# Ordering the reuse of the two u_sum staging halves on the scalar engine in the wide U phase (g >= WIDE)

A Trainium2 kernel in raw Bass, reviewed for correctness before it was run.

## The reference

~~~python
import math
import jax, jax.numpy as jnp
from jax import lax
import numpy as np
D_MODEL = 1024
BATCH = 1
SEQ = 256
DEPTH = 1
MOBA_HEADS = 8
MOBA_HEAD_DIM = 64
MOBA_WIDTH = MOBA_HEADS * MOBA_HEAD_DIM
MOBA_BLOCK = 256
MOBA_TOPK = 3
MOBA_QCHUNK = 16
HGRN_HEADS = 4
HGRN_EXPAND = 128
HGRN_HEAD_DIM = 128
HGRN_WIDTH = HGRN_HEADS * HGRN_EXPAND
HGRN_CHUNK = 64
IN_SIZES = (MOBA_WIDTH, MOBA_WIDTH, MOBA_WIDTH,
            HGRN_WIDTH, HGRN_WIDTH, HGRN_WIDTH, HGRN_WIDTH,
            D_MODEL, D_MODEL)
IN_COLS = sum(IN_SIZES)
PEER_HEADS = 8
PEER_NKEYS = 128
PEER_EXPERTS = PEER_NKEYS * PEER_NKEYS
PEER_KEY_DIM = 128
PEER_HALF = PEER_KEY_DIM // 2
PEER_TOPK = 16
PEER_TOKEN_CHUNK = 512
DEEPNORM_ALPHA = (2.0 * DEPTH) ** 0.25
DEEPNORM_BETA = (8.0 * DEPTH) ** -0.25
LN_EPS = 1e-5
RMS_EPS = 1e-6
kernel_name = "hybrid_moba_hgrn2_peer_deepnorm_adaln"
F32 = jnp.float32
def layer_norm(x, g, b):
    xf = x.astype(F32)
    mu = jnp.mean(xf, -1, keepdims=True)
    var = jnp.mean(jnp.square(xf - mu), -1, keepdims=True)
    y = (xf - mu) * lax.rsqrt(var + LN_EPS)
    return (y * g.astype(F32) + b.astype(F32)).astype(x.dtype)
def alibi_slopes(n_heads):
    return jnp.exp2(-8.0 * jnp.arange(1, n_heads + 1, dtype=F32) / n_heads)
def moba_attention(q, k, v):
    B, S, H, dh = q.shape
    BS = MOBA_BLOCK
    nb = -(-S // BS)
    s_pad = nb * BS
    pad = ((0, 0), (0, s_pad - S), (0, 0), (0, 0))
    q = jnp.pad(q, pad).transpose(0, 2, 1, 3) * (dh ** -0.5)
    k = jnp.pad(k, pad).transpose(0, 2, 1, 3)
    v = jnp.pad(v, pad).transpose(0, 2, 1, 3)
    kb = k.reshape(B, H, nb, BS, dh)
    vb = v.reshape(B, H, nb, BS, dh)
    kmean = jnp.mean(kb.astype(F32), axis=3)
    gate = jnp.einsum('bhsd,bhnd->bhsn', q.astype(F32), kmean)
    qblk = jnp.arange(s_pad) // BS
    past = jnp.arange(nb)[None, :] < qblk[:, None]
    gate = jnp.where(past, gate, -jnp.inf)
    topk = min(MOBA_TOPK, nb)
    gval, gidx = lax.top_k(gate, topk)
    gvalid = jnp.isfinite(gval)
    slopes = alibi_slopes(H)
    bi = jnp.arange(B)[:, None, None, None]
    hi = jnp.arange(H)[None, :, None, None]
    offs = jnp.arange(BS)
    QC = MOBA_QCHUNK
    n_q = s_pad // QC
    def chunk(ci):
        p = ci * QC
        qc = lax.dynamic_slice_in_dim(q, p, QC, axis=2)
        idx = lax.dynamic_slice_in_dim(gidx, p, QC, axis=2)
        val = lax.dynamic_slice_in_dim(gvalid, p, QC, axis=2)
        qpos = p + jnp.arange(QC)
        j = p // BS
        k_own = lax.dynamic_index_in_dim(kb, j, axis=2, keepdims=False)
        v_own = lax.dynamic_index_in_dim(vb, j, axis=2, keepdims=False)
        dist_own = (qpos[:, None] - (j * BS + offs)[None, :]).astype(F32)
        s_own = (jnp.einsum('bhqd,bhkd->bhqk', qc, k_own).astype(F32)
                 - slopes[None, :, None, None] * dist_own[None, None])
        s_own = jnp.where(dist_own[None, None] >= 0, s_own, -jnp.inf)
        k_sel = kb[bi, hi, idx]
        v_sel = vb[bi, hi, idx]
        kpos_sel = idx[..., None] * BS + offs
        dist_sel = (qpos[None, None, :, None, None] - kpos_sel).astype(F32)
        s_sel = (jnp.einsum('bhqd,bhqnkd->bhqnk', qc, k_sel).astype(F32)
                 - slopes[None, :, None, None, None] * dist_sel)
        s_sel = jnp.where(val[..., None], s_sel, -jnp.inf)
        scores = jnp.concatenate([s_own, s_sel.reshape(B, H, QC, topk * BS)], axis=-1)
        probs = jax.nn.softmax(scores, axis=-1).astype(v.dtype)
        p_own = probs[..., :BS]
        p_sel = probs[..., BS:].reshape(B, H, QC, topk, BS)
        return (jnp.einsum('bhqk,bhkd->bhqd', p_own, v_own)
                + jnp.einsum('bhqnk,bhqnkd->bhqd', p_sel, v_sel))
    out = lax.map(chunk, jnp.arange(n_q))
    out = out.transpose(1, 0, 3, 2, 4).reshape(B, s_pad, H, dh)[:, :S]
    return out.reshape(B, S, H * dh)
def hgrn2(q, f_logit, i, g, lb, norm_g):
    B, S, _ = q.shape
    H, dk, dv, C = HGRN_HEADS, HGRN_EXPAND, HGRN_HEAD_DIM, HGRN_CHUNK
    nC = S // C
    def heads(t, d):
        return t.astype(F32).reshape(B, nC, C, H, d).transpose(0, 3, 1, 2, 4)
    lbf = lb.astype(F32)
    f = lbf + (1.0 - lbf) * jax.nn.sigmoid(f_logit.astype(F32))
    qh = heads(jax.nn.silu(q.astype(F32)), dk)
    kh = heads(1.0 - f, dk)
    lfh = heads(jnp.log(f), dk)
    vh = heads(i, dv)
    b = jnp.cumsum(lfh, axis=3)
    b_last = b[:, :, :, -1:, :]
    b_ref = b[:, :, :, C // 2:C // 2 + 1, :]
    a = jnp.einsum('bhntd,bhnsd->bhnts', qh * jnp.exp(b - b_ref), kh * jnp.exp(b_ref - b))
    causal = jnp.tril(jnp.ones((C, C), dtype=bool))
    a = jnp.where(causal, a, 0.0)
    o_intra = jnp.einsum('bhnts,bhnsv->bhntv', a, vh)
    ds = jnp.einsum('bhnsd,bhnsv->nbhdv', kh * jnp.exp(b_last - b), vh)
    decay = jnp.exp(b_last[:, :, :, 0, :]).transpose(2, 0, 1, 3)
    def step(state, inp):
        d, dsc = inp
        return d[..., None] * state + dsc, state
    s0 = jnp.zeros((B, H, dk, dv), F32)
    _, s_prev = lax.scan(step, s0, (decay, ds))
    o_inter = jnp.einsum('bhntd,nbhdv->bhntv', qh * jnp.exp(b), s_prev)
    o = (o_intra + o_inter).transpose(0, 2, 3, 1, 4).reshape(B, S, H, dv)
    o = o * lax.rsqrt(jnp.mean(o * o, axis=-1, keepdims=True) + RMS_EPS)
    o = o.reshape(B, S, H * dv) * norm_g.astype(F32) * jax.nn.silu(g.astype(F32))
    return o.astype(q.dtype)
def peer(h, wq, subkeys, u_tab, v_tab):
    B, S, D = h.shape
    T = B * S
    tc = math.gcd(T, PEER_TOKEN_CHUNK)
    H, K, NK = PEER_HEADS, PEER_TOPK, PEER_NKEYS
    hf = h.reshape(T // tc, tc, D)
    def chunk(xc):
        q = (xc @ wq).astype(F32).reshape(tc, H, 2, PEER_HALF)
        s = jnp.einsum('thpd,hpnd->thpn', q, subkeys.astype(F32))
        sv, si = lax.top_k(s, K)
        cand = (sv[:, :, 0, :, None] + sv[:, :, 1, None, :]).reshape(tc, H, K * K)
        cidx = (si[:, :, 0, :, None] * NK + si[:, :, 1, None, :]).reshape(tc, H, K * K)
        best, pos = lax.top_k(cand, K)
        eidx = jnp.take_along_axis(cidx, pos, axis=-1)
        gates = jax.nn.softmax(best, axis=-1)
        u = u_tab[eidx]
        act = jax.nn.gelu(jnp.einsum('td,thkd->thk', xc, u).astype(F32), approximate=False)
        w = (gates * act).astype(xc.dtype)
        return jnp.einsum('thk,thkd->td', w, v_tab[eidx])
    return lax.map(chunk, hf).reshape(B, S, D)
def setup_inputs(seed: int = 0) -> dict:
    key = jax.random.key(seed)
    ks = jax.random.split(key, 20)
    D, L = D_MODEL, DEPTH
    n = jax.random.normal
    return {
        'x': n(ks[0], (BATCH, SEQ, D), F32),
        'c': n(ks[1], (BATCH, D), F32),
        'w_ada': n(ks[2], (L, D, 6 * D), F32) * (0.5 * D ** -0.5),
        'b_ada': n(ks[3], (L, 6 * D), F32) * 0.01,
        'w_in': n(ks[4], (L, D, IN_COLS), F32) * D ** -0.5,
        'w_branch_a': n(ks[5], (L, MOBA_WIDTH, D), F32) * (MOBA_WIDTH ** -0.5 * DEEPNORM_BETA),
        'w_branch_b': n(ks[6], (L, HGRN_WIDTH, D), F32) * (HGRN_WIDTH ** -0.5 * DEEPNORM_BETA),
        'w_out': n(ks[7], (L, D, D), F32) * (D ** -0.5 * DEEPNORM_BETA),
        'hgrn_lb': 1.0 + 0.1 * n(ks[8], (L + 1, HGRN_WIDTH), F32),
        'hgrn_norm_g': 1.0 + 0.01 * n(ks[9], (L, HGRN_WIDTH), F32),
        'ln1_g': 1.0 + 0.01 * n(ks[10], (L, D), F32),
        'ln1_b': 0.01 * n(ks[11], (L, D), F32),
        'peer_wq': n(ks[12], (L, D, PEER_HEADS * PEER_KEY_DIM), F32) * D ** -0.5,
        'peer_subkeys': n(ks[13], (L, PEER_HEADS, 2, PEER_NKEYS, PEER_HALF), F32) * PEER_HALF ** -0.5,
        'peer_u': n(ks[14], (L, PEER_EXPERTS, D), F32) * D ** -0.5,
        'peer_v': n(ks[15], (L, PEER_EXPERTS, D), F32) * DEEPNORM_BETA,
        'ln2_g': 1.0 + 0.01 * n(ks[16], (L, D), F32),
        'ln2_b': 0.01 * n(ks[17], (L, D), F32),
    }
def reference(x, c, w_ada, b_ada, w_in, w_branch_a, w_branch_b, w_out, hgrn_lb, hgrn_norm_g,
              ln1_g, ln1_b, peer_wq, peer_subkeys, peer_u, peer_v, ln2_g, ln2_b):
    B, S, D = x.shape
    lb_all = jnp.cumsum(jax.nn.softmax(hgrn_lb.astype(F32), axis=0), axis=0)
    split_at = [int(v) for v in np.cumsum(IN_SIZES)[:-1]]
    for l in range(DEPTH):
        ada = jax.nn.silu(c) @ w_ada[l] + b_ada[l]
        sh1, sc1, gt1, sh2, sc2, gt2 = jnp.split(ada[:, None, :], 6, axis=-1)
        h = x * (1.0 + sc1) + sh1
        proj = h @ w_in[l]
        qa, ka, va, hq, hf, hi, hg, ga, gb = jnp.split(proj, split_at, axis=-1)
        mh = (B, S, MOBA_HEADS, MOBA_HEAD_DIM)
        ya = moba_attention(qa.reshape(mh), ka.reshape(mh), va.reshape(mh))
        yb = hgrn2(hq, hf, hi, hg, lb_all[l], hgrn_norm_g[l])
        mixed = (jax.nn.sigmoid(ga) * (ya @ w_branch_a[l])
                 + jax.nn.sigmoid(gb) * (yb @ w_branch_b[l]))
        x = layer_norm(DEEPNORM_ALPHA * x + gt1 * (mixed @ w_out[l]), ln1_g[l], ln1_b[l])
        h2 = x * (1.0 + sc2) + sh2
        y = peer(h2, peer_wq[l], peer_subkeys[l], peer_u[l], peer_v[l])
        x = layer_norm(DEEPNORM_ALPHA * x + gt2 * y, ln2_g[l], ln2_b[l])
    return x
_drawn_inputs = setup_inputs
def setup_inputs(seed=0):
    import zlib
    import numpy as np
    out = dict(_drawn_inputs(seed))
    spreads = {}
    factors = {'b_ada': 5.304,
     'hgrn_lb': 23.841,
     'hgrn_norm_g': 200.0,
     'ln1_g': 66.909,
     'ln1_b': 66.349,
     'ln2_g': 194.414,
     'ln2_b': 188.271,
     'w_branch_a': 2.78}
    for name, (base, spread) in spreads.items():
        noise = np.random.default_rng([zlib.crc32(name.encode()), seed]).standard_normal(out[name].shape)
        drawn = base * np.exp(spread * noise) if base else spread * noise
        out[name] = __import__('jax').numpy.asarray(drawn.astype(out[name].dtype))
    for name, factor in factors.items():
        out[name] = (out[name] * factor).astype(out[name].dtype)
    return out
~~~

## The kernel before

This version failed with a data race:

~~~text
RaceCondition: Single-core race (core 0)
WRITE(u_sum_166) without proper synchronization with prior op READ(u_sum_166) which is Activation instruction #342, but this WRITE is only synchronized with Activation instructions through #339.
Prior Instruction I-2527 : ACT Activation wait:S[u_summed]>=1 out=[dt.float32@W_157_set+20480:[[32768, 128], [1, 256]]] in=[dt.float32@u_sum_166_set:[[512, 128], [1, 256]], 0, 1, 0] func=ActivationFunctionType.Gelu 
Current Instruction I-2532 : ACT Activation wait:S[piece_used]>=139 out=[dt.float32@u_sum_166_set:[[512, 128], [1, 256]]] in=[dt.float32@pw1_set+256:[[512, 128], [1, 256]], 0, 1, 0] func=ActivationFunctionType.Copy  update:S[u_half_copied]++1
~~~

Parts that the change does not touch are left out, as marked.

~~~python
from contextlib import ExitStack
import concourse.bass as bass
from concourse import mybir
P = 128
F32 = mybir.dt.float32
F32R = mybir.dt.float32r
U32 = mybir.dt.uint32
I32 = mybir.dt.int32
ALU = mybir.AluOpType
ACT = mybir.ActivationFunctionType
AX = mybir.AxisListType.X
T = 256
TT = T // P
D = 1024
KC = D // P
HEADS = 8
DH = 64
HG = 4
CH = 64
NCH = T // CH
NK = 128
PH = 8
TOPK = 16
ALPHA = 2.0 ** 0.25
LN_EPS = 1e-5
RMS_EPS = 1e-6
NEG = -3.0e38
FAR = 1.0e30
HF, HQ, HI, QA, KA, VA, HGATE, GA, GB = 0, 2, 4, 6, 8, 10, 12, 14, 18
BRANCH, WOUT, WQ, NA = 22, 26, 30, 34
NATURAL = set(range(HI, HI + 2)) | set(range(HGATE, HGATE + 2)) | set(range(VA, VA + 2)) | set(range(WOUT, WQ))
DVE_EVAC = set(range(HQ, HQ + 2)) | set(range(HGATE, HGATE + 2)) | set(range(BRANCH, WQ))
NG = NK // 2
RING = 4
FIRST = 6
FW = 256 * FIRST
UP = 2 * (NA - FIRST)
VP = UP + NK
SCORES_AFTER = (4, 8, 11, 14)
POOL_PIECES = 26
EXP_AFTER = (12, 36)
NORMAL_AT = 74
INDEX_AFTER = 38
OH = P // 4
OH_AT = [82 + 11 * n // 8 for n in range(OH)]
GA_U = OH_AT[0] // 2
WIDE = 40
ZERO = 256
ZERO_DMAS = 16
def taken(g):
    return sum(1 for p in OH_AT if p // 2 <= g)
ADA_W, ADA_SLOTS = 1024, 4
ADA_TILES = 3 * KC
CHUNK_SLOTS = 3
# ... lines 55 to 58 left out
ADDED = 2 * (WQ - FIRST) + 1
# ... lines 60 to 76 left out
def layer(nc, xT_d, x_d, c_d, ada1_d, w_ada_d, b_cols_d, b_ada_d, w1_d, ws_d, lb_d, norm_g_d, ln1_g_d, ln1_b_d, ln1_cols_d,
          keys_d, u_d, v_d, ln2_g_d, ln2_b_d, x1_d, gates_d, out_d):
    with ExitStack() as ctx:
# ... lines 80 to 82 left out
        def sem(name):
            return ctx.enter_context(nc.semaphore(name))
# ... lines 85 to 89 left out
        SM, AR = 16384, 17344
# ... lines 91 to 173 left out
        h2f = sb("h2f", AR + 20480, [KC, T])
        qpT = sb("qpT", AR + 20480, [PH, T])
        keys = sb("keys", AR + 27648, [PH, 2 * NK])
        R0 = AR + 32768
        s_cut = sb("s_cut", R0 + 256, [2, NK])
        cand = sb("cand", R0 + 512, [TOPK, TOPK])
        c_cut = sb("c_cut", R0 + 768, [TOPK * TOPK])
        eq = sb("eq", R0 + 1024, [2, TOPK, TOPK])
        top_v = sb("top_v", R0 + 1536, [2, TOPK])
        top_i = sb("top_i", R0 + 1568, [2, TOPK], U32)
        pos = sb("pos", R0 + 1632, [TOPK], U32)
        posf = sb("posf", R0 + 1680, [2, TOPK])
        best = [sb("best0", R0 + 1712, [PH, TOPK]), sb("best1", R0 + 2816, [PH, TOPK])]
        ij = [sb("ij0", R0 + 1840, [2, PH, TOPK]), sb("ij1", R0 + 2560, [2, PH, TOPK])]
        gate = [sb("gate0", AR + 126 * T, [PH, TOPK]), sb("gate1", R0 + 2432, [PH, TOPK])]
        place = sb("place", AR + 127 * T, [PH, TOPK], I32)
        place_f = sb("place_f", R0 + 2096, [PH, TOPK])
        zero = sb("zero", AR + 35328, [ZERO])
        W = sb("W", AR, [NK, T])
        oh_i = [sb(f"oh_i{k}", AR + 32768 + 1024 * k, [4, P]) for k in range(2)]
        oh_j = [sb(f"oh_j{k}", AR + 32768 + 1024 * k + 512, [4, P]) for k in range(2)]
        ws_hi = sb("ws_hi", AR + 32768, [RING, T], F32R)
        ws_lo = sb("ws_lo", AR + 33792, [RING, T], F32R)
        idx = sb("idx", AR + 34816, [3, P])
        g_row = sb("g_row", AR + 34816, [RING, P])
        u_sum = sb("u_sum", R0 + 2432, [2, T])
        assert base + 4 * (R0 + 2944) <= nc.sbuf_usable_end
        E0, E_ROWS = AR, 36
        x1_b = sb("x1_b", E0, [TT, D])
        gt2_b = sb("gt2_b", E0 + 2048, [D])
        ln2_g = sb("ln2_g", E0 + 3072, [D])
        ln2_b = sb("ln2_b", E0 + 4096, [D])
        z2 = sb("z2", E0 + 5120, [TT, D])
        ln1_g = sb("ln1_g", E0 + 7168, [D])
        ln1_b = sb("ln1_b", E0 + 8192, [D])
        ada2 = [sb(f"ada2_{s}", AR + 12288 + 1024 * s, [D]) for s in range(2)]
        gt2_acc = [sb(f"gt2_acc{s}", AR + 10240 + 1024 * s, [D]) for s in range(2)]
        def bank(name):
            return ctx.enter_context(nc.psum_tensor(name, [P, 512], F32))
        pw = [bank("pw0"), bank("pw1")]
        pv = [bank("pv0"), bank("pv1")]
        px = [bank("px0"), bank("px1"), bank("px2"), bank("px3")]
        p1 = [pw[1], pv[0], pv[1], px[1], px[2], px[3]]
        def x1_columns(t, k):
            bank = pv[0] if t == 1 and k in (2, 3) else px[2 * t + k // 4]
            return bank[:, (k % 4) * P:(k % 4 + 1) * P]
        def u_bank(g, e):
            return (pw, pv)[e][g % 2]
        def acc_bank(b):
            return p1[b] if b < FIRST else pw[b % 2]
        iota_p = pv[0][:, 0:P]
        top_b = pv[0][:, P:P + TOPK]
        top_f = pv[0][:, P + TOPK:P + 3 * TOPK].rearrange("p (a k) -> p a k", a=2)
        pos2 = pv[0][:, P + 3 * TOPK:P + 5 * TOPK].bitcast(U32).rearrange("p (a k) -> p a k", a=2)
        raw_landed = [sem(f"raw_landed{s}") for s in range(RING)]
        hi_ready, lo_ready = sem("hi_ready"), sem("lo_ready")
        neg_ready, lo_added = sem("neg_ready"), sem("lo_added")
        piece_used = sem("piece_used")
        act_took, dve_took = sem("act_took"), sem("dve_took")
        c_landed, small_landed, norm_landed = sem("c_landed"), sem("small_landed"), sem("norm_landed")
        ada1_head_landed = sem("ada1_head_landed")
        x_chunk_landed = [sem(f"x_chunk_landed{c}") for c in range(KC)]
        raw1_head_landed = sem("raw1_head_landed")
        ada1_landed = [sem(f"ada1_landed{s}") for s in range(CHUNK_SLOTS)]
        ada1_end_landed = sem("ada1_end_landed")
        raw1_landed = [sem(f"raw1_landed{s}") for s in range(CHUNK_SLOTS)]
        hi1_ready, lo1_ready, part_ready, mod1_done, h_hi_ready, h_lo_ready, chunk_used, first_done = (sem(s) for s in (
            "hi1_ready", "lo1_ready", "part_ready", "mod1_done", "h_hi_ready", "h_lo_ready", "chunk_used", "first_done"))
        halves_ready = sem("halves_ready")
        sum_chain, b_cols_ready, mod1_copied = sem("sum_chain"), sem("b_cols_ready"), sem("mod1_copied")
        ada2_landed = [sem(f"ada2_landed{s}") for s in range(2)]
        gt2_summed, gt2_bias_landed, gt2_done, gt2_added = (sem(s) for s in (
            "gt2_summed", "gt2_bias_landed", "gt2_done", "gt2_added"))
        ada_landed = [sem(f"ada_landed{s}") for s in range(ADA_SLOTS)]
        ada_done = sem("ada_done")
        consts = sem("consts")
        pool_chain, dve_chain, act_chain = sem("pool_chain"), sem("dve_chain"), sem("act_chain")
        lb_landed, prod_ready = sem("lb_landed"), sem("prod_ready")
        lb_e_ready, c_sig_ready, lb_max_ready = sem("lb_e_ready"), sem("c_sig_ready"), sem("lb_max_ready")
        act_hi, act_lo = sem("act_hi"), sem("act_lo")
        sig_done = sem("sig_done")
        f_ready, lf_ready, d_ready, e_ready, qk_ready = (sem(s) for s in (
            "f_ready", "lf_ready", "d_ready", "e_ready", "qk_ready"))
        aT_done, aT_copied, aT_ready = sem("aT_done"), sem("aT_copied"), sem("aT_ready")
        kl_done, kl_ready = sem("kl_done"), sem("kl_ready")
        ds_done, state_ready = sem("ds_done"), sem("state_ready")
        o_done, o_copied, ss_ready, rms_ready, yb_ready, ybT_done = (sem(s) for s in (
            "o_done", "o_copied", "ss_ready", "rms_ready", "yb_ready", "ybT_done"))
        s_done, s_max, p_exp, p_ready, pT_done, pT_ready, pv_done, ya_copied = (sem(s) for s in (
            "s_done", "s_max", "p_exp", "p_ready", "pT_done", "pT_ready", "pv_done", "ya_copied"))
        gt1_bias_landed = sem("gt1_bias_landed")
        gt1_done, mod2_done, gt1_ready = sem("gt1_done"), sem("mod2_done"), sem("gt1_ready")
        gates_ready, mix_ready, m_hi_ready, m_lo_ready = (sem(s) for s in (
            "gates_ready", "mix_ready", "m_hi_ready", "m_lo_ready"))
        x_landed, keys_cleared, keys_landed = sem("x_landed"), sem("keys_cleared"), sem("keys_landed")
        var_ready, std_ready, x1_ready, x1T_done, h2f_ready = (sem(s) for s in (
            "var_ready", "std_ready", "x1_ready", "x1T_done", "h2f_ready"))
        mod2_ln_ready, tile0_done, shift1_ready = sem("mod2_ln_ready"), sem("tile0_done"), sem("shift1_ready")
        xn_ready = [sem(f"xn_ready{t}") for t in range(TT)]
        h2f_act_ready = sem("h2f_act_ready")
        h2_hi_ready, h2_lo_ready = sem("h2_hi_ready"), sem("h2_lo_ready")
        x1_spilled = sem("x1_spilled")
        out_done = sem("out_done")
        score_done, score_used = sem("score_done"), sem("score_used")
        best_ready, gate_exp, gate_ready = sem("best_ready"), sem("gate_exp"), sem("gate_ready")
        zero_ready, zero_landed = sem("zero_ready"), sem("zero_landed")
        idxT_done, idx_ready = sem("idxT_done"), sem("idx_ready")
        scattered = sem("scattered")
        g_landed = [sem(f"g_landed{s}") for s in range(RING)]
        u_half_copied, u_summed = sem("u_half_copied"), sem("u_summed")
        u_out, u_gated, w_gated = sem("u_out"), sem("u_gated"), sem("w_gated")
        oh_ready, oh_used, g_lower_taken, g_upper_taken = (sem(s) for s in (
            "oh_ready", "oh_used", "g_lower_taken", "g_upper_taken"))
        wsplit_hi, wsplit_lo = sem("wsplit_hi"), sem("wsplit_lo")
        end_landed, y_done = sem("end_landed"), sem("y_done")
        x1_back = sem("x1_back")
        var2_ready, std2_ready, rstd_ready, shift_ready, zn_ready, z2_scaled = (sem(s) for s in (
            "var2_ready", "std2_ready", "rstd_ready", "shift_ready", "zn_ready", "z2_scaled"))
        z2_ready = sem("z2_ready")
        block = ctx.enter_context(nc.Block())
        def piece_src(m):
            if m < UP:
                return ws_d[m // 2][:, (m % 2) * 1024:(m % 2 + 1) * 1024]
            src, r = (u_d, m - UP) if m < VP else (v_d, m - VP)
            return src[r // 2][:, (r % 2) * 1024:(r % 2 + 1) * 1024]
        @block.sync
        def _(sp):
            def load_piece(m):
                if m - RING == ADDED:
                    sp.wait_ge(hi_ready, ADDED + 1)
                elif m >= RING:
                    sp.wait_ge(lo_ready, lo_count(m - RING))
                sp.dma_start(raw[:, m % RING], piece_src(m)).then_inc(raw_landed[m % RING], 16)
            def load_block(b):
                load_piece(2 * (b - FIRST))
                load_piece(2 * (b - FIRST) + 1)
            def load_ada1(c):
                s = c % CHUNK_SLOTS
                if c >= CHUNK_SLOTS:
                    sp.wait_ge(part_ready, c - CHUNK_SLOTS + 1)
                if 0 < c < KC - 1:
                    sp.dma_start(ada1[s][:, :, :], ada1_d[c]).then_inc(ada1_landed[s], 16)
                else:
                    sp.dma_start(ada1[s][:, 0:4], ada1_d[c][:, 0:4]).then_inc(ada1_landed[s], 16)
                    sp.dma_start(ada1[s][:, 4:8], ada1_d[c][:, 4:8]).then_inc(ada1_end_landed if c else ada1_head_landed, 16)
            def load_raw1(c):
                s = c % CHUNK_SLOTS
                if c >= CHUNK_SLOTS:
                    sp.wait_ge(lo1_ready, c - CHUNK_SLOTS + 1)
                sp.dma_start(raw1[s][:, :], w1_d[c]).then_inc(raw1_landed[s], 16)
            def load_x(c):
                sp.dma_start(xT[:, c], xT_d[c * P:(c + 1) * P]).then_inc(x_chunk_landed[c], 16)
            def load_ada(t):
                third, k, half = ada_tile(t)
                if t >= ADA_SLOTS:
                    sp.wait_ge(ada_done, t - ADA_SLOTS + 1)
                col = half * ADA_W
                sp.dma_start(ada[:, t % ADA_SLOTS], w_ada_d[k * P:(k + 1) * P, col:col + ADA_W]) \
                    .then_inc(ada_landed[t % ADA_SLOTS], 16)
            sp.dma_start(c_col[:, :], c_d).then_inc(c_landed, 16)
            load_ada1(0)
            sp.dma_start(raw1[0][:, 0:FW // 2], w1_d[0][:, 0:FW // 2]).then_inc(raw1_landed[0], 16)
            load_x(0)
            sp.dma_start(raw1[0][:, FW // 2:FW], w1_d[0][:, FW // 2:FW]).then_inc(raw1_head_landed, 16)
            for c in range(1, KC):
                load_ada1(c)
                load_x(c)
                load_raw1(c)
            load_block(FIRST)
            load_block(FIRST + 1)
            for t in ada_at(FIRST) + ada_at(FIRST + 1):
                load_ada(t)
            sp.dma_start(norm_g[:, :], norm_g_d.partition_broadcast(P)).then_inc(norm_landed, 16)
            for b in range(FIRST + 2, NA):
                load_block(b)
                for t in ada_at(b):
                    load_ada(t)
                if b == BRANCH + 2:
                    sp.wait_ge(pv_done, HEADS)
                    sp.dma_start(x_nat[:, :, :], x_d.rearrange("(a p) n -> p a n", p=P)).then_inc(x_landed, 16)
                    sp.dma_start(ln_cols[:, :], ln1_cols_d).then_inc(x_landed, 16)
                    sp.wait_ge(o_done, TT)
                    sp.dma_start(gt1[:, :], b_ada_d[0:1, 2 * D:3 * D].rearrange("a n -> (a n)").partition_broadcast(P)) \
                        .then_inc(gt1_bias_landed, 16)
                if b == WQ:
                    sp.wait_ge(keys_cleared, 1)
                    for half in range(2):
                        q = slice(half * DH, (half + 1) * DH)
                        sp.dma_start(keys[q, :, half * NK:(half + 1) * NK], keys_d[q]).then_inc(keys_landed, 16)
            def load_gates(r):
                if r >= RING:
                    sp.wait_ge(w_gated, r - RING + 1)
                sp.dma_start(g_row[:, r % RING], gates_d[r * P * P:(r + 1) * P * P].rearrange("(i t) o -> i (t o)", i=P)) \
                    .then_inc(g_landed[r % RING], 16)
            for m in range(UP, VP + NK):
                if m == VP:
                    sp.wait_ge(scattered, 16 * PH * TOPK)
                    sp.wait_ge(oh_ready, OH)
                    for r in range(RING):
                        load_gates(r)
                load_piece(m)
                r = m - VP
                if r >= RING:
                    load_gates(r)
                if GT2_LOAD <= r < GT2_LOAD + 4 * KC and (r - GT2_LOAD) % 4 == 0:
                    k = (r - GT2_LOAD) // 4
                    if k == 0:
                        sp.wait_ge(piece_used, VP + GT2_ROW)
                    if k >= 2:
                        sp.wait_ge(gt2_summed, k - 1)
                    sp.dma_start(ada2[k % 2][:, :], w_ada_d[k * P:(k + 1) * P, 3 * D:4 * D]).then_inc(ada2_landed[k % 2], 16)
            for half in range(2):
                q = slice(half * 512, (half + 1) * 512)
                sp.wait_ge(z2_scaled, 2 * half + 2)
                sp.dma_start(out_d[0:P, q], z2[:, 0, q]).then_inc(out_done, 16)
            sp.wait_ge(z2_ready, 1)
            sp.dma_start(out_d[P:2 * P, 512:1024], z2[:, 1, 512:1024]).then_inc(out_done, 16)
            sp.wait_ge(z2_scaled, 5)
            sp.dma_start(out_d[P:2 * P, 0:512], z2[:, 1, 0:512]).then_inc(out_done, 16)
            sp.wait_ge(out_done, 64)
        @block.gpsimd
# ... lines 395 to 479 left out
        def _(act):
# ... lines 481 to 595 left out
                    for t, src in enumerate((pv[1], px[3])):
                        act.wait_ge(kl_done, t + 1)
                        copy(kl_nat[:, t], src[:, :].rearrange("p (h t) -> p h t", h=HG)).then_inc(kl_ready, 1)
                if b == 19:
                    for t, src in enumerate((px[3], pv[0])):
                        act.wait_ge(o_done, t + 1)
                        copy(o_nat[:, t], src[:, :]).then_inc(o_copied, 1)
                h = b - 13
                if 0 <= h < HEADS:
                    act.wait_ge(s_max, h + 1)
                    x = h % 2
                    for t, q in enumerate((slice(0, P), slice(P, 3 * P))):
                        last = nc.scalar.activation(prob[:, x, q], prob[:, x, q], ACT.Exp,
                                                    bias=rmax[:, 2 * x + t:2 * x + t + 1],
                                                    accum_out=rsum[:, 2 * x + t:2 * x + t + 1])
                    last.then_inc(p_exp, 1)
                h = b - 14
                if 0 <= h < HEADS:
                    act.wait_ge(pT_done, h + 1)
                    if h >= 1:
                        act.wait_ge(pv_done, h)
                    copy(pT[:, :], px[1][:, 0:3 * P]).then_inc(pT_ready, 1)
                if b == 19:
                    act.wait_ge(ss_ready, 1)
                    nc.scalar.activation(rms[:, :], sumsq[:, :], ACT.Sqrt).then_inc(rms_ready, 1)
                for h in range(1, HEADS, 2):
                    if b == h + 15:
                        act.wait_ge(pv_done, h + 1)
                        copy(yaT[:, h // 2], px[2][:, 0:T]).then_inc(ya_copied, 1)
                if b == 21:
                    for t, src in enumerate((pv[1], px[3])):
                        act.wait_ge(ybT_done, t + 1)
                        last = copy(y_hi[:, 4:8, t * P:(t + 1) * P], src[:, :].rearrange("p (h t) -> p h t", h=HG))
                    last.then_inc(act_hi, 1)
                if b == 22:
                    act.wait_ge(ya_copied, HEADS // 2)
                    copy(y_hi[:, 0:4], yaT[:, :, :]).then_inc(act_hi, 1)
                if b == 23:
                    for dst in (sig_a, sig_b):
                        act.wait_ge(act_took, evac_count(GB + 3))
                        last = nc.scalar.activation(dst[:, :, :], dst[:, :, :], ACT.Sigmoid)
                    last.then_inc(gates_ready, 1)
                if BRANCH <= e < BRANCH + 4:
                    r = e - BRANCH
                    act.wait_ge(mix_ready, r + 1)
                    copy(m_hi[:, 2 * r:2 * r + 2], mix[:, :].rearrange("p (c t) -> p c t", c=2)).then_inc(m_hi_ready, 1)
                if e == WOUT + 1:
                    act.wait_ge(consts, 1)
                    nc.scalar.activation(warm[:, :], ones_col[:, :], ACT.Sqrt)
                if e == WOUT + 3:
                    def root(t):
                        act.wait_ge(var_ready, t + 1)
                        nc.scalar.activation(std[:, t:t + 1], std[:, t:t + 1], ACT.Sqrt).then_inc(std_ready, 1)
                    def h2_columns(t, ks):
                        for k in ks:
                            last = nc.scalar.activation(h2f[:, k, t * P:(t + 1) * P], x1_columns(t, k),
                                                        ACT.Identity, scale=mod2[:, KC + k:KC + k + 1], bias=mod2[:, k:k + 1])
                        return last
                    def h2_hi(t, half):
                        q = slice(half * 4, half * 4 + 4)
                        copy(a_hi[:, q, t * P:(t + 1) * P], h2f[:, q, t * P:(t + 1) * P]).then_inc(h2_hi_ready, 1)
                    root(0)
                    act.wait_ge(shift1_ready, 1)
                    for half in range(2):
                        q = slice(half * 512, (half + 1) * 512)
                        nc.scalar.activation(x1[:, 0, q], x1[:, 0, q], ACT.Identity, scale=rstd[:, 0:1], bias=shift1[:, :]) \
                            .then_inc(xn_ready[0], 1)
                    act.wait_ge(mod2_ln_ready, 1)
                    act.wait_ge(x1T_done, 1)
                    h2_columns(0, (0, 1))
                    root(1)
                    h2_columns(0, (2, 3)).then_inc(h2f_act_ready, 1)
                    act.wait_ge(h2f_act_ready, 1)
                    h2_hi(0, 0)
                    act.wait_ge(x1T_done, 4)
                    h2_columns(1, (2, 3)).then_inc(h2f_act_ready, 1)
                    act.wait_ge(h2f_act_ready, 2)
                    act.wait_ge(h2f_ready, 1)
                    h2_hi(1, 0)
                    h2_columns(0, range(4, 8)).then_inc(h2f_act_ready, 1)
                    act.wait_ge(h2f_act_ready, 3)
                    h2_hi(0, 1)
                    act.wait_ge(h2f_ready, 2)
                    h2_hi(1, 1)
                    split_block(b)
                if WQ <= e:
                    take_query(e - WQ)
            take_query(2)
            split_hi(UP)
            split_hi(UP + 1)
            split_hi(UP + 2)
            take_query(3)
            split_hi(UP + 3)
            def split_w(v):
                act.wait_ge(w_gated, v + 1)
                if v >= RING:
                    act.wait_ge(piece_used, VP + v - RING + 1)
                copy(ws_hi[:, v % RING], W[:, v]).then_inc(wsplit_hi, 1)
            def take_upper(n):
                act.wait_ge(oh_used, n + 1)
                row, t = OH_AT[n] // 2 * 2, T - 4 * n - 4
                copy(W[:, row:NK, t:t + 4], px[n % 4][:, :].rearrange("p (t j) -> p j t", t=4)[:, row:NK]) \
                    .then_inc(g_upper_taken, 1)
            def gelu(p):
                g, e = divmod(p, 2)
                act.wait_ge(u_summed, p - 2 * WIDE + 1)
                left = T - 4 * taken(g)
                last = nc.scalar.activation(W[:, p, 0:left], u_sum[:, e, 0:left], ACT.Gelu)
                if left < T:
                    last = nc.scalar.activation(u_bank(g, e)[:, left:T], u_sum[:, e, left:T], ACT.Gelu)
                if e:
                    last.then_inc(u_out, 1)
            for g in range(NG):
                if g == 8:
                    act.wait_ge(x1_spilled, 16)
                if g == NG - 1:
                    act.wait_ge(scattered, 16 * PH * TOPK)
                    for r in range(RING):
                        split_w(r)
                if g >= WIDE:
                    for e in range(2):
                        p = 2 * g + e
                        act.wait_ge(piece_used, UP + p + 1)
                        copy(u_sum[:, e], u_bank(g, e)[:, T:2 * T]).then_inc(u_half_copied, 1)
                        if p > 2 * WIDE:
                            gelu(p - 1)
                        split_hi(UP + p + 4)
                        if p in OH_AT:
                            take_upper(OH_AT.index(p))
                    continue
                split_hi(UP + 2 * g + 4)
                if g == INDEX_AFTER + 1:
                    act.wait_ge(idxT_done, 1)
                    copy(idx[:, :, :], pv[1][:, 0:3 * P].rearrange("p (a t) -> p a t", a=3)).then_inc(idx_ready, 1)
                act.wait_ge(piece_used, UP + 2 * g + 2)
                src = pw[g % 2][:, :].rearrange("p (j t) -> p j t", j=2)
                nc.scalar.activation(W[:, 2 * g:2 * g + 2, :], src, ACT.Gelu).then_inc(u_out, 1)
                split_hi(UP + 2 * g + 5)
                for t in range(TT):
                    if g == EXP_AFTER[t]:
                        act.wait_ge(best_ready, t + 1)
                        nc.scalar.activation(gate[t][:, :], gate[t][:, :], ACT.Exp).then_inc(gate_exp, 1)
            gelu(2 * NG - 1)
            for v in range(NK - RING):
                split_hi(VP + v + RING)
                split_w(v + RING)
            nc.scalar.activation(warm[:, :], ones_col[:, :], ACT.Sqrt)
            for t in range(TT):
                act.wait_ge(var2_ready, t + 1)
                nc.scalar.activation(std[:, t:t + 1], std[:, t:t + 1], ACT.Sqrt).then_inc(std2_ready, 1)
                if t == 0:
                    act.wait_ge(shift_ready, 1)
                    for half in range(2):
                        nc.scalar.activation(z2[:, 0, half * 512:(half + 1) * 512], px[half][:, :], ACT.Identity,
                                             scale=rstd[:, 0:1], bias=shift[:, :]).then_inc(zn_ready, 1)
                else:
                    act.wait_ge(rstd_ready, 1)
                    copy(z2[:, 1, 0:512], px[2][:, :], scale=rstd[:, 1:2]).then_inc(zn_ready, 1)
        @block.tensor
        def _(pe):
            def three(out, pairs, start=True, stop=True):
                for x, (lh, ll, rh, rl) in enumerate(pairs):
                    nc.tensor.matmul(out, lh, rh, start=start and x == 0, stop=False)
                    nc.tensor.matmul(out, lh, rl, start=False, stop=False)
                    last = nc.tensor.matmul(out, ll, rh, start=False, stop=stop and x == len(pairs) - 1)
                return last
            def weights(m):
                return w_hi[:, m % RING], w_lo[:, m % RING]
            def columns_piece(m, out, act_chunk=0, chunks=KC, cols=P, halves=None, x_hi=a_hi, x_lo=a_lo):
                hi, lo = (w.rearrange("p (k c) -> p k c", k=chunks) for w in weights(m))
                if halves is not None:
                    for half in range(2):
                        pe.wait_ge(h2_lo_ready, 2 * half + 2)
                        last = three(out, [(hi[:, k], lo[:, k], a_hi[:, k], a_lo[:, k])
                                           for k in range(half * KC // 2, (half + 1) * KC // 2)], start=half == 0, stop=half == 1)
                    last.then_inc(piece_used, 1)
                    return
                for c in range(cols // P):
                    q = slice(c * P, (c + 1) * P)
                    last = three(out[:, c * T:(c + 1) * T],
                                 [(hi[:, k, q], lo[:, k, q], x_hi[:, act_chunk + k], x_lo[:, act_chunk + k])
                                  for k in range(chunks)])
                last.then_inc(piece_used, 1)
            def rows_piece(b, h, x_hi, x_lo, late=False):
                hi, lo = (w.rearrange("p (k c) -> p k c", k=KC // 2) for w in weights(2 * (b - FIRST) + h))
                for t in range(TT):
                    q = slice(t * P, (t + 1) * P)
                    for ks in (range(2), range(2, 4)):
                        if late and t == 0 and ks[0]:
                            pe.wait_ge(m_lo_ready, 4)
                        last = three(pw[b % 2][:, t * T:(t + 1) * T],
                                     [(x_hi[:, 4 * h + k, q], x_lo[:, 4 * h + k, q], hi[:, k], lo[:, k]) for k in ks],
                                     start=h == 0 and t == 0 and ks[0] == 0, stop=h == 1 and t == 1 and ks[0] == 2)
                last.then_inc(piece_used, 1)
            def rows_block(b, x_hi, x_lo):
                for t, bk in enumerate((pw[b % 2], pv[b % 2])):
                    q = slice(t * P, (t + 1) * P)
                    for h in range(2):
                        hi, lo = (w.rearrange("p (k c) -> p k c", k=KC // 2) for w in weights(2 * (b - FIRST) + h))
                        last = three(bk[:, 0:256], [(x_hi[:, 4 * h + k, q], x_lo[:, 4 * h + k, q], hi[:, k], lo[:, k])
                                                    for k in range(KC // 2)], start=h == 0, stop=h == 1)
                        if t:
                            last.then_inc(piece_used, 1)
                    if t == 0:
                        last.then_inc(tile0_done, 1)
            def transposed_x1():
                for half in range(2):
                    pe.wait_ge(xn_ready[0], half + 1)
                    transposes_x1(0, range(4 * half, 4 * half + 4))
                for n, ks in enumerate((range(2), range(2, 4), range(4, 8))):
                    pe.wait_ge(xn_ready[1], n + 1)
                    transposes_x1(1, ks)
            def transposes_x1(t, ks):
                for k in ks:
                    last = nc.tensor.transpose(x1_columns(t, k), x1[:, t, k * P:(k + 1) * P], ident[:, :])
                last.then_inc(x1T_done, 1)
            def mod1(c):
                pe.wait_ge(part_ready, c + 1)
                for s in range(2):
                    last = nc.tensor.matmul(px[0][:, 2 * c + s:2 * c + s + 1], part[c % 2][:, 0, s * P:(s + 1) * P],
                                            ones_col[:, :], start=True, stop=True)
                last.then_inc(mod1_done, 1)
            def first_block(b, c):
                hi, lo = (w[c % 2][:, 256 * b:256 * (b + 1)] for w in (hi1, lo1))
                for s in range(2):
                    q = slice(s * P, (s + 1) * P)
                    pair = (a_hi[:, c, q], a_lo[:, c, q], hi, lo) if b in NATURAL else (hi[:, q], lo[:, q], a_hi[:, c], a_lo[:, c])
                    last = three(p1[b][:, s * T:(s + 1) * T], [pair], start=c == 0 and s == 0, stop=c == KC - 1 and s == 1)
                if c == KC - 1:
                    last.then_inc(first_done, 1)
                return last
            pe.wait_ge(consts, 1)
            for i in range(20):
                nc.tensor.matmul(px[3][:, 0:P], ones_pp[:, :], ones_pp[:, :], start=True, stop=True)
# ... lines 830 to 977 left out
            def u_piece(g, e):
                m = UP + 2 * g + e
                pe.wait_ge(lo_ready, lo_count(m))
                if e == 0:
                    if g < 2:
                        pe.wait_ge(act_took, evac_count(WQ + 2 + g))
                    elif g - 2 < GA_U:
                        pe.wait_ge(u_out, g - 1)
                    else:
                        pe.wait_ge(u_gated, g - 1 - GA_U)
                if g < WIDE:
                    columns_piece(m, pw[g % 2][:, e * T:(e + 1) * T])
                    return
                if g == WIDE + 1 and e == 0:
                    pe.wait_ge(idx_ready, 1)
                bank = u_bank(g, e)
# ... lines 994 to 1062 left out
        def _(dve):
# ... lines 1064 to 1446 left out
            def take_lower(n):
                rows, t = OH_AT[n] // 2 * 2, T - 4 * n - 4
                dve.wait_ge(g_upper_taken, n + 1)
                dve.wait_ge(u_out, OH_AT[n] // 2)
                w = W[:, 0:rows, t:t + 4]
                v.tensor_tensor(w, px[n % 4][:, :].rearrange("p (t j) -> p j t", t=4)[:, 0:rows], w, ALU.mult) \
                    .then_inc(g_lower_taken, 1)
            def gate_u(g):
                dve.wait_ge(u_out, g + 1)
                dve.wait_ge(g_upper_taken, taken(g))
                q = slice(T - 4 * taken(g), T)
# ... lines 1458 to 1461 left out
            def add_halves(p):
                dve.wait_ge(u_half_copied, p - 2 * WIDE + 1)
                u = u_sum[:, p % 2]
                v.tensor_tensor(u, u_bank(p // 2, p % 2)[:, 0:T], u, ALU.add).then_inc(u_summed, 1)
# ... lines 1466 to 1483 left out
            def gate_w(r):
                dve.wait_ge(g_landed[r % RING], 16 * (r // RING + 1))
                dve.wait_ge(u_out, r // 2 + 1)
                v.tensor_tensor(W[:, r, 0:P], W[:, r, 0:P], g_row[:, r % RING], ALU.mult).then_inc(w_gated, 1)
            def split_w(r):
# ... lines 1489 to 1492 left out
            for p in range(m - UP - 3, 2 * NG):
                if p == 2 * NG - 1:
                    for r in range(RING):
                        split_w(r)
                if p > 2 * WIDE:
                    add_halves(p - 1)
                if p % 2 and p // 2 - 1 >= GA_U:
# ... lines 1500 to 1576 left out
def kernel(**inputs):
# ... lines 1578 to 1610 left out
    args = [nc.dram_tensor(k, x.shape, mybir.dt.from_np(x.dtype), kind="ExternalInput").ap() for k, x in arrays.items()]
    args.append(nc.dram_tensor("x1_spill", (T, D), F32).ap())
    args.append(nc.dram_tensor("gates_spill", (NK * P * P, 1), F32).ap())
    args.append(nc.dram_tensor("out_0", (T, D), F32, kind="ExternalOutput").ap())
# ... lines 1615 to 1618 left out
~~~

## The change

From group WIDE on, each U piece leaves two partial sums in one PSUM bank. ACT copies the upper half into `u_sum`, DVE adds the lower half in place, and ACT applies Gelu one piece later. The two `u_sum` halves alternate with piece parity, so the copy of piece p must follow the Gelu of piece p-2. The change makes the even Gelu signal a new semaphore, `u_first_out`, keeps `u_out` for the odd Gelu, and has ACT wait on the matching one before it refills a half.

~~~diff
--- before.py
+++ after.py
@@ -280,8 +280,9 @@
         idxT_done, idx_ready = sem("idxT_done"), sem("idx_ready")
         scattered = sem("scattered")
         g_landed = [sem(f"g_landed{s}") for s in range(RING)]
         u_half_copied, u_summed = sem("u_half_copied"), sem("u_summed")
+        u_first_out = sem("u_first_out")
         u_out, u_gated, w_gated = sem("u_out"), sem("u_gated"), sem("w_gated")
         oh_ready, oh_used, g_lower_taken, g_upper_taken = (sem(s) for s in (
             "oh_ready", "oh_used", "g_lower_taken", "g_upper_taken"))
         wsplit_hi, wsplit_lo = sem("wsplit_hi"), sem("wsplit_lo")
@@ -702,10 +703,9 @@
                 left = T - 4 * taken(g)
                 last = nc.scalar.activation(W[:, p, 0:left], u_sum[:, e, 0:left], ACT.Gelu)
                 if left < T:
                     last = nc.scalar.activation(u_bank(g, e)[:, left:T], u_sum[:, e, left:T], ACT.Gelu)
-                if e:
-                    last.then_inc(u_out, 1)
+                last.then_inc(u_out if e else u_first_out, 1)
             for g in range(NG):
                 if g == 8:
                     act.wait_ge(x1_spilled, 16)
                 if g == NG - 1:
@@ -715,8 +715,10 @@
                 if g >= WIDE:
                     for e in range(2):
                         p = 2 * g + e
                         act.wait_ge(piece_used, UP + p + 1)
+                        if g > WIDE:
+                            act.wait_ge(u_out if e else u_first_out, g if e else g - WIDE)
                         copy(u_sum[:, e], u_bank(g, e)[:, T:2 * T]).then_inc(u_half_copied, 1)
                         if p > 2 * WIDE:
                             gelu(p - 1)
                         split_hi(UP + p + 4)
~~~

## The check

The check is the build for the chip, then a run in the instruction-level simulator with its race detector on. The run must end, and the outputs must be finite and agree with the reference within bounds. The ways it can end:

A. it passes
B. a data race: two accesses to the same memory (SBUF, PSUM or DRAM) that nothing orders, a PSUM bank conflict among them
C. a semaphore race: a wait that different increments can meet, or an increment or clear that is not ordered with a wait and can change what the wait sees
D. deadlock or hang: instructions wait on each other for ever, whether the build finds the cycle, the simulator stops, or the run times out
E. NaN or inf turns up in an output or on the way
F. wrong values: finite, but they differ from the reference by more than the check allows
G. a read of memory that was never written or still holds another tile's data, or an access out of bounds
H. the build refuses the kernel: no space, an operand or instruction that the hardware rules do not allow, or a check of the builder such as low-precision accumulation
I. the chip stops the program with an error

## The review, before the run

**Reported race.** The flagged pair is gelu(80) reading `u_sum[:, 0]` and the copy for p=82 (`piece_used>=139` = 56+82+1).
- Even half: gelu(80) raises `u_first_out` to 1. The copy at g=41, e=0 waits `g - WIDE` = 1; at g=42 it waits 2, raised by gelu(82) during p=83.
- Odd half: groups 0 to 39 give `u_out` = 40 and gelu(81) makes it 41. The copy at g=41, e=1 waits 41.
- The last pair is g=63: `u_first_out>=23` from gelu(124) and `u_out>=63` from gelu(125).
- Each awaited Gelu comes earlier in ACT's own stream, so the new waits cannot deadlock.

**Split Gelu.** When `left < T`, the increment sits on the second activation. It covers the first, because the detector counts ACT instructions "through" a number. `left` never falls below 128.

**Semaphores.** `u_first_out` and `u_out` are raised only by ACT, and `u_out` keeps its counts for PE and DVE. The visible allocations come to roughly 155.

**Copy, add, Gelu chain.** `u_half_copied` and `u_summed` order ACT to DVE to ACT. gelu(p-2) has waited on `u_summed` before the copy of p, so DVE's in-place write is ordered too.

**PSUM.** The DVE add follows the ACT copy of the same bank. PE returns to a bank after `u_out` or `u_gated`. No hole is visible here, though part of this code is omitted.

**SBUF overlays of u_sum.** It occupies R0+2432 to R0+2944.
- `gate1`, `ij1` and `best1` lie under it. ACT waits `idxT_done` at g=39, and the first two copies already ran without complaint.
- `zero` also overlaps it, but `ij1` already covers those words and comes later.
- `g_row` starts at AR+34816 = R0+2048 and holds RING*P = 512 words, ending at R0+2560. So `g_row[:, 3]` is exactly R0+2432 to R0+2560, the same words as `u_sum[:, 0, 0:128]`.

**Who orders g_row[:, 3] against u_sum[:, 0].** SP issues the first four gate loads at `m == VP`, after `scattered`, `oh_ready>=OH`, and the earlier `load_piece(VP-1)` wait on the low part of piece UP+123.
- ACT splits piece UP+123 at p=119, so that wait covers ACT only to about there.
- The 32nd one-hot precedes `take_upper(31)`, which ACT runs at p=124 before gelu(124) is issued at p=125. `oh_ready` therefore cannot order the load after gelu(124).
- `scattered` counts Pool's scatter DMAs. Nothing visible makes them wait for late Gelus, and ACT itself waits on `scattered` at g=63.
- So nothing orders the DMA write of `g_row[:, 3]` after the copy of p=124, `add_halves(124)` or gelu(124). The accesses of p=122 look equally exposed.

The later side is protected. At g=63 ACT runs `split_w(r)` for r=0 to 3, which waits for `w_gated>=4`. Hence gate row 3 is consumed before the copy of p=126. The second load of that slot (r=7) follows the low part of VP+3, whose high part ACT splits after gelu(126). Only the first load is open.

The DMA guide in the Trainium skill says that a DMA's ordering comes from semaphore waits, so issue order protects nothing here. If the load lands early, the copies of p=122 and p=124 overwrite row 3's gates. If it lands late, it overwrites a sum before Gelu reads it. A detector working from synchronisation flags the pair in either case. The old run stopped at p=82, so it never reached this place.

Least trusted place: `load_gates(r)` for r=3 under `if m == VP`, against `u_sum[:, 0]`.

**Numerics and shapes.** The arithmetic is unchanged by the edit and all copies are [P, T].

A 5%, B 86%, C 1%, D 2%, E 1%, F 4%, G 1%, H 0%, I 0%

Forecast: B.

## The result

The version read memory that it had not written, or went out of bounds.

~~~text
RuntimeError: Attempt to read data for sbuf tensor u_sum_166 (id: 123) accessed memory that's potentially conflicting with
  - g_row_165 (line 82, 
~~~

## The repair

A later version passed the same check. Against the failing version:

~~~diff
--- before.py
+++ after.py
@@ -190,19 +190,20 @@
         place_f = sb("place_f", R0 + 2096, [PH, TOPK])
         zero = sb("zero", AR + 35328, [ZERO])
         W = sb("W", AR, [NK, T])
         oh_i = [sb(f"oh_i{k}", AR + 32768 + 1024 * k, [4, P]) for k in range(2)]
         oh_j = [sb(f"oh_j{k}", AR + 32768 + 1024 * k + 512, [4, P]) for k in range(2)]
         ws_hi = sb("ws_hi", AR + 32768, [RING, T], F32R)
         ws_lo = sb("ws_lo", AR + 33792, [RING, T], F32R)
         idx = sb("idx", AR + 34816, [3, P])
         g_row = sb("g_row", AR + 34816, [RING, P])
-        u_sum = sb("u_sum", R0 + 2432, [2, T])
+        u_sum = sb("u_sum", R0 + 2560, [2, T])
+        assert base + 4 * (R0 + 3072) <= nc.sbuf_usable_end
         assert base + 4 * (R0 + 2944) <= nc.sbuf_usable_end
         E0, E_ROWS = AR, 36
         x1_b = sb("x1_b", E0, [TT, D])
         gt2_b = sb("gt2_b", E0 + 2048, [D])
         ln2_g = sb("ln2_g", E0 + 3072, [D])
         ln2_b = sb("ln2_b", E0 + 4096, [D])
         z2 = sb("z2", E0 + 5120, [TT, D])
         ln1_g = sb("ln1_g", E0 + 7168, [D])
         ln1_b = sb("ln1_b", E0 + 8192, [D])
~~~

## Why

**The fault.** Two hand-placed SBUF tensors share words. `R0 = AR + 32768`, so `g_row = sb("g_row", AR + 34816, [RING, P])` starts at R0+2048. It holds 4 × 128 = 512 words and ends at R0+2560. `u_sum = sb("u_sum", R0 + 2432, [2, T])` runs from R0+2432 to R0+2944. The shared words are R0+2432 to R0+2560, which are exactly `g_row[:, 3]` and `u_sum[:, 0, 0:128]`.

The overlap would be harmless if their uses were ordered, and the printed waits do not order them. SP issues the first load of gate row 3 under `if m == VP:`, with UP = 56 and VP = 184.
- For r < RING, `load_gates` has no `w_gated` wait.
- The earlier `load_piece(VP-1)` waits on the low part of piece 179 = UP+123. ACT issues `split_hi(UP + p + 4)` for that piece at p = 119, after gelu(118).
- `oh_ready` ends with one-hot 31, which DVE makes at p = `OH_AT[29]` = 82 + 319//8 = 121. ACT runs `take_upper(31)` at p = 124, and gelu(124) follows at p = 125.

No printed wait holds the load until the even half of `u_sum` is finished. Even pieces 122 and 124 are the candidates.

**The message.** In the printed code two places read `u_sum`: the DVE add in `add_halves` and the ACT Gelu in `gelu`, whose second activation, when `left < T`, reads none of the shared words. The likely order is this:
1. ACT copies an even piece into `u_sum[:, 0]`.
2. The gate DMA writes `g_row[:, 3]` over its first 128 words.
3. The add or the Gelu reads `u_sum`, finds bytes that belong to `g_row_165`, and the simulator refuses the read.

Piece 126 is not a candidate for the first load. At g = 63 ACT runs `split_w(r)` for r = 0 to 3 before that copy, so `w_gated` has reached 4 and gate row 3 is already used.

**The edit under review.** It did not create the overlap, because both declarations are in the earlier version. That run stopped at the copy for p = 82 (`piece_used` 139 = 56 + 82 + 1), after gelu(80) had read `u_sum` without complaint. The new waits on `u_first_out` and `u_out` cure the old race: the repair leaves them alone, and the repaired version passes.

**The repair.** `u_sum = sb("u_sum", R0 + 2560, [2, T])` does the work. `u_sum` now begins where `g_row` ends, so no order of the gate load can touch it. This cures the fault and does not merely silence the check. The new assert up to R0+3072 only confirms that the moved tensor fits. The old assert at R0+2944 stays, and the new one implies it. `u_sum` still lies over `zero`, `ij1` and `best1`, and the passing run accepts that.

**Not settled.** The message is cut off and names no instruction, so neither the piece nor the reading engine is known. It is also unclear why the race detector did not report the DMA write first. It may compare accesses only within one tensor, or its check may simply have come later.

## On a chip

Yes, depending on timing. With no printed semaphore wait between the gate DMA and the ACT and DVE accesses, a load landing between a copy and its reads would put gate values into the sums that Gelu reads, and one landing before a copy could lose gate row 3 if the row has not been used yet, so `W[:, p, 0:128]` or that row's gates could come out wrong with no error. This rests on the code's addresses and waits, and on the Trainium skill's DMA page, which gives the completion semaphore and the issuing engine's wait as the ordering a kernel has; no chip run is shown.

## The review in hindsight

The review found the cause and chose the wrong letter. It worked out that `g_row[:, 3]` is "the same words as `u_sum[:, 0, 0:128]`", showed that the load at `m == VP` is unordered, and named that place as the least trusted. It also saw that the earlier run stopped too soon to reach it.

The step that went wrong is "A detector working from synchronisation flags the pair in either case." That assumed the race detector would match a write through `g_row` with a read through `u_sum`, two tensors at overlapping addresses, and would do so before any other check. The only race message available had `u_sum_166` on both sides, so it was no evidence for a match across names.

The review's own sentence "If it lands late, it overwrites a sum before Gelu reads it" describes a read of bytes holding another tensor's data, which is G. It gave G 1%. Once the cause was an overlay of two separately named tensors, G deserved a share close to that of B.

## What to carry to other kernels

When tensors are placed by hand, compute the first and last word of each and list every pair that overlaps. An assert on the end of memory, as here, says nothing about a neighbour. For each overlapping pair, find the wait that orders each use of one before the next write of the other, in both directions and with DMA loads included; if there is none, moving one tensor to words that nothing live shares can be the simplest cure. When the previous run stopped early, treat everything after that point as untested, and remember that an unordered overlay may surface as a race, as a refused read or as wrong values.
